# A change to a kernel

A Trainium2 kernel in raw Bass. Each change is traced through the code before it is run; then its result is given, and at the end why.

## The inputs

From the reference program:

~~~python
D_MODEL = 1024
BATCH = 1
SEQ = 512
DEPTH = 1
CHUNK = 64
Q_BLOCK = 128
HEAD_DIM = 64
N_DIFF_HEADS = 4
N_SB_HEADS = 8
DIFF_WIDTH = N_DIFF_HEADS * 2 * HEAD_DIM
SB_WIDTH = N_SB_HEADS * HEAD_DIM
MIX_WIDTH = DIFF_WIDTH + SB_WIDTH
IN_WIDTH = 3 * MIX_WIDTH
D_FF = 4 * D_MODEL
ROPE_THETA = 10000.0
NORM_EPS = 1e-6
N_MOD = 6
DEPTH_2 = 2
N_MIXERS = 2
EXPAND = 2
D_INNER = EXPAND * D_MODEL
CONV_WIDTH = 31
CONV_IN_PROJ = 3 * D_INNER
RET_HEADS = 4
RET_QK_DIM = D_MODEL // RET_HEADS
RET_V_DIM = D_INNER // RET_HEADS
RET_IN_PROJ = 2 * RET_HEADS * RET_QK_DIM + 2 * D_INNER
CHUNK_2 = 128
ROPE_BASE = 10000.0
EPS = 1e-6
N_CONV_LAYERS = (DEPTH_2 + 1) // 2
N_RET_LAYERS = DEPTH_2 // 2
_first_inputs = second_inputs
_narrow_inputs = second_inputs
M_HEADS = 8
M_DQK = 64
M_DV = 128
M_QK = M_HEADS * M_DQK
M_V = M_HEADS * M_DV
M_CONV = 4
S_HEADDIM = 64
S_INNER = D_MODEL
S_HEADS = S_INNER // S_HEADDIM
S_GROUPS = 4
S_STATE = 128
S_CONV = 4
D_FF_3 = 2752
FFN_CONV = 3
def setup_inputs(seed=0):
    out = dict(first_inputs(seed))
    for name, value in second_inputs(seed + 1).items():
        if name != "x":
            out[name + "_2"] = value
    for name, value in third_inputs(seed + 2).items():
        if name != "x":
            out[name + "_3"] = value
    return out
def setup_inputs(seed=0):
    import zlib
    import numpy as np
    out = dict(_drawn_inputs(seed))
    spreads = {}
    factors = {'mix_norm_g': 3.235, 'lambda_q1': 5.858, 'lambda_k2': 8.0, 'diff_subln_g': 4.43}
    for name, (base, spread) in spreads.items():
        noise = np.random.default_rng([zlib.crc32(name.encode()), seed]).standard_normal(out[name].shape)
        drawn = base * np.exp(spread * noise) if base else spread * noise
        out[name] = __import__('jax').numpy.asarray(drawn.astype(out[name].dtype))
    for name, factor in factors.items():
        out[name] = (out[name] * factor).astype(out[name].dtype)
    return out
~~~

## The kernel

This version passes the check below. Parts that the changes do not touch are left out, as marked.

~~~python
import math
from contextlib import ExitStack, contextmanager
import concourse.bass as bass
import numpy as np
from concourse import mybir
F32 = mybir.dt.float32
F32R = mybir.dt.float32r
I32 = mybir.dt.int32
ALU = mybir.AluOpType
ACT = mybir.ActivationFunctionType
AX_X = mybir.AxisListType.X
ds = bass.ds
P = 128
S = 512
NB = S // P
D = 1024
KC = D // P
TW = 256
# ... lines 19 to 23 left out
CONV_K = 31
# ... lines 25 to 32 left out
EXP_AND_LOG = "natural_log_exp_and_others"
# ... lines 34 to 72 left out
    for _ in range(3):
# ... lines 74 to 82 left out
def col(st, name, c, rows=P):
# ... lines 84 to 86 left out
def sems(nc, ctx, prefix, names):
# ... lines 88 to 99 left out
        self.ctx, self.programs, self.inner = ctx, {}, []
# ... lines 101 to 111 left out
    ctx = ExitStack()
    met, = sems(nc, ctx, name, "met")
    part = Part(ctx)
# ... lines 115 to 122 left out
    part.follow = follow
    return part
def zeroing(steps, passed=None):
    part = Part(ExitStack())
    done = [s for step in steps if isinstance(step, Part) for s in SEMS_OF.get(id(step.ctx), [])]
    @part.sync
    def _(sp):
        if passed:
            sp.wait_ge(*passed)
        for s in done:
            sp.sem_clear(s)
# ... lines 134 to 141 left out
    for n, part in enumerate(parts):
        before = meeting(nc, f"{name}{n}")
        for engine in ("sync", "gpsimd"):
# ... lines 145 to 152 left out
        def _(sp):
            for s in FINISHED:
                sp.sem_clear(s)
        for part in parts:
# ... lines 157 to 160 left out
    for part in parts:
        for p in [part] + part.inner:
            p.ctx.close()
    FINISHED[:] = CURRENT
    CURRENT.clear()
# ... lines 166 to 176 stand in the diff
        nonlocal r
        n = vec.shape[0]
        st.col0[name] = r
        full = n // P
        at = 0
# ... lines 182 to 214 left out
    part, beside_weights, columns, lam_part = (Part(c) for c in (ctx, *(ExitStack() for _ in range(3))))
    part.c_act = c_act
    part.first_turned = turned, 1
    @part.sync
    def _(sp):
        sp.dma_start(xt, t["x"][0].rearrange("(b p) n -> p b n", p=P)).then_inc(x_in, 16)
    @part.scalar
    def _(act):
        act.dma_start(st.small[:, 8:8 + KC], t["c"][0].rearrange("(k p) -> p k", p=P)).then_inc(c_in, 16)
        act.dma_start(st.squares[:, 0:2, :].rearrange("p s n -> p (s n)"), t["squares"][:, 0:2 * P]).then_inc(squares_in, 16)
        act.wait_ge(cleared, 1)
        for dst, src in first_moves:
            act.dma_start(dst, src).then_inc(first_rows_in, 16)
# ... lines 228 to 233 stand in the diff
    def small_loads(sp):
        sp.dma_start(st.squares[:, 2:, :].rearrange("p s n -> p (s n)"), t["squares"][:, 2 * P:]).then_inc(others_in, 16)
        for n, name in enumerate(("lambda_q1", "lambda_k1", "lambda_q2", "lambda_k2")):
            sp.dma_start(lam[:, n, :], t[name].to_broadcast([P, 64])).then_inc(lam_in, 16)
    @beside_weights.scalar
    def _(act):
        for dst, src in other_moves:
            act.dma_start(dst, src).then_inc(rows_in, 16)
        act.dma_start(st.inv_freq[:, :], t["inv_freq"]).then_inc(heads_in, 16)
        for n, (name, h) in enumerate((("m_i_bias_3", M_HEADS), ("m_f_bias_3", M_HEADS),
                                       ("s_dt_bias_3", S_HEADS), ("s_a_log_3", S_HEADS))):
            act.dma_start(st.heads[0:h, n:n + 1], t[name].rearrange("a h -> h a")).then_inc(heads_in, 16)
        act.dma_start(st.skip_row[:, :], t["s_d_3"].to_broadcast([P, S_HEADS])).then_inc(heads_in, 16)
    @lam_part.scalar
    def _(act):
        act.wait_ge(lam_done, 1)
        act.activation(st.small[:, 2:4], st.small[:, 0:2], ACT.Exp).then_inc(lam_done, 1)
    @part.gpsimd
    def _(pool):
        pool.memset(rows.rearrange("p s n -> p (s n)"), 0.0).then_inc(cleared, 1)
    @part.tensor
    def _(pe):
        pe.wait_ge(squares_in, 16)
        pe.wait_ge(x_in, 16)
        for c in range(KC):
            if c >= 4:
                pe.wait_ge(x_out, c - 3)
# ... lines 261 to 263 left out
        pe.wait_ge(first_rows_in, 16 * len(first_moves))
        pe.transpose(st.PS[:, 7, 0:P], rows[:, 0, :], st.ident).then_inc(turned, 1)
    @part.vector
    def _(dve):
        for e, c in st.eps.items():
            ins = dve.memset(c, e)
        ins.then_inc(params_out, 1)
    @columns.tensor
    def _(pe):
        pe.wait_ge(rows_in, 16 * len(other_moves))
        for s in range(1, 8):
            mm = pe.transpose(st.PS[:, 4 + (s - 1) // 4, (s - 1) % 4 * P:(s - 1) % 4 * P + used[s]],
                              rows[0:used[s], s, :], st.ident[0:used[s], 0:used[s]])
        mm.then_inc(turned, 1)
    @columns.scalar
    def _(act):
        act.wait_ge(turned, 2)
        act.activation(st.params[:, P:5 * P], st.PS[:, 4, :], ACT.Copy)
        act.activation(st.params[:, 5 * P:n_rows], st.PS[:, 5, 0:tail_rows], ACT.Copy).then_inc(params_out, 1)
    @columns.vector
    def _(dve):
        dve.wait_ge(heads_in, 16 * n_heads)
        skips = st.skip_row.rearrange("p (c h) -> p h c", h=2)
        for half in range(2):
            rows_of = slice(64 * half, 64 * half + 64)
            dve.tensor_copy(st.skip[rows_of, :], skips[rows_of, half, :])
    @lam_part.vector
    def _(dve):
        dve.wait_ge(others_in, 16)
        for k, name in enumerate(("ident", "causal_neg", "strict_neg")):
# ... lines 294 to 298 left out
        dve.tensor_reduce(st.small[:, 0:1], lam[:, 4, :], AX_X, ALU.add)
        dve.tensor_reduce(st.small[:, 1:2], lam[:, 5, :], AX_X, ALU.add).then_inc(lam_done, 1)
        dve.wait_ge(lam_done, 2)
        dve.tensor_tensor(st.small[:, 4:5], st.small[:, 3:4], st.small[:, 2:3], ALU.subtract)
# ... lines 303 to 315 stand in the diff
        nc, ctx, "ada", "asked added by_pe later_added later_summed")
    first = 2 * D // TW
# ... lines 318 to 324 stand in the diff
    part, credits, rest, later_v = (Part(c) for c in (ctx, *(ExitStack() for _ in range(3))))
    assert later % N == 0
    def load(sp, slot, s, turn, c0):
        sp.wait_ge(free[s], turn + 1)
        sp.sem_inc(asked, 1)
        sp.dma_start(slot, w[:, :, ds(c0, TW)]).then_inc(landed[s], 16)
    @part.sync
    def _(sp):
        for n in range(first):
            load(sp, SLOT(n % N), n % N, n // N, n * TW)
        sp.wait_ge(free[0], rounds + 1)
    def second_slot_free(sp):
        sp.wait_ge(free[1], rounds + 1)
    def load_later(sp, n):
        if n < 2:
            sp.wait_ge(free[2 + n], rounds + 1)
        load(sp, LATER_SLOT(n % N), n % N, n // N + rounds, (first + n) * TW)
    @credits.gpsimd
    def _(pool):
        for s in range(N):
            pool.nop().then_inc(free[s], 1)
    @part.tensor
    def _(pe):
        column = lambda n, b: st.PS[:, 6, 2 * n + b:2 * n + b + 1]
# ... lines 349 to 357 stand in the diff
            for b in range(2):
                for k in range(KC):
                    mm = pe.matmul(column(n, b), SLOT(n % N)[:, k, b * P:(b + 1) * P], silu_c[:, k:k + 1],
                                   start=(k == 0), stop=(k == KC - 1))
# ... lines 362 to 377 stand in the diff
            if k < 2:
                dve.tensor_scalar(a, tile[:, k, :], silu_c[:, k:k + 1], None, ALU.mult)
            else:
                dve.scalar_tensor_tensor(a, tile[:, k, :], silu_c[:, k:k + 1], a, ALU.mult, ALU.add)
            if k % 2 and k < KC - 1:
                dve.drain()
    @part.vector
    def _(dve):
# ... lines 386 to 394 stand in the diff
        dve.drain()
        g = st.params[:, st.col0[name]:st.col0[name] + KC]
        dve.scalar_tensor_tensor(st.gain[:, norm * KC:(norm + 1) * KC],
                                 st.mod[:, 24 * norm + 8:24 * norm + 16], 1.0, g, ALU.add, ALU.mult)
    @rest.vector
    def _(dve):
        dve.wait_ge(*first_turned)
        dve.tensor_copy(st.params[:, 0:P], st.PS[:, 7, 0:P])
        dve.wait_ge(by_pe, 1)
        dve.drain()
        bias_and_gain(dve, 0, 2 * KC, 0, "mix_norm_g")
    @later_v.vector
    def _(dve):
        dve.drain()
        with dve.Fori(0, later // N) as i:
            for s in range(N):
                dve.wait_ge(landed[s], i * 16 + 16 * (rounds + 1))
                even = later_sums[:, ds(i * N + s, 1), :]
                accumulate(dve, LATER_SLOT(s)[:, :, :], even.rearrange("p a n -> p (a n)"), odd_sum)
                dve.drain().then_inc(free[s], 1)
                dve.tensor_tensor(even.rearrange("p a n -> p (a n)"), even.rearrange("p a n -> p (a n)"), odd_sum, ALU.add)
                dve.drain().then_inc(later_added, 1)
    def sum_later(n0, n1):
        sums_of = Part(ExitStack())
        @sums_of.tensor
        def _(pe):
            pe.wait_ge(later_added, n1)
            for n in range(n0, n1):
                for b in range(2):
                    mm = pe.matmul(st.PS[:, 6, 2 * (first + n) + b:2 * (first + n) + b + 1],
                                   later_sums[:, n, b * P:(b + 1) * P], st.ones[:, 0:1], start=True, stop=True)
            mm.then_inc(later_summed, 1)
# ... lines 427 to 431 left out
    def _(dve):
        dve.wait_ge(later_summed, len(later_pe))
        bias_and_gain(dve, 2 * KC, 5 * KC, 1, "ffn_norm_g")
    part.second_slot_free = second_slot_free
    first_slot_read = free[0], rounds + 1 + later // N
    return credits, part, rest, load_later, later_v, later_pe, later_end, first_slot_read
def last_modulation_parts(nc, st, t, name, memory_free):
    ctx = ExitStack()
    N, first = D // TW, 5 * D // TW
    landed = sems(nc, ctx, name, " ".join(f"landed{n}" for n in range(N)))
    added, summed = sems(nc, ctx, name, "added summed")
    SLOT = lambda n: st.spare[:, (4 * n + 8) % 16:(4 * n + 8) % 16 + 4, :].rearrange("p c (h n) -> p (c h) n", h=2)
    sums = st.A[:, 16:18, :].rearrange("p c (h n) -> p (c h) n", h=2)
    odd = st.extra[:, 0, 0:TW]
    silu_c = st.small[:, 8:8 + KC]
    column = lambda n, b: st.PS[:, 7, 2 * (first + n) + b:2 * (first + n) + b + 1]
    w = t["ada_w"][0].rearrange("(k p) n -> p k n", p=P)
    def load(sp):
# ... lines 450 to 452 left out
    def add_up(dve, n):
# ... lines 454 to 470 left out
    part = Part(ctx)
    @part.vector
    def _(dve):
        dve.wait_ge(summed, 1)
        a, b = 5 * KC, 6 * KC
        dve.tensor_tensor(st.mod[:, a:b], st.PS[:, 7, a:b],
                          st.params[:, st.col0["ada_b"] + a:st.col0["ada_b"] + b], ALU.add)
        dve.drain()
    return part, load, add_up, sum_up
def norm_part(nc, st, name, src, width, eps, gain, shift=None, out=None, split=None, centre=False,
              silu=False, times=None, tmp=None, scratch=None, src_ready=None, banks=(4, 5), banks_free=None):
    ctx = ExitStack()
    n = len(src)
    squared, added, rstd_in, scaled = sems(nc, ctx, name, "squared added rstd scaled")
    total, centred = sems(nc, ctx, name, "total centred") if centre else [None, None]
    silued, timed = sems(nc, ctx, name, "silued timed") if silu else [None] * 2
    hi_in, lo_in = sems(nc, ctx, name, "hi lo") if split else [None, None]
    scratch = st.spare[:, 0:6, :] if scratch is None else scratch
    mean, rstd = (scratch[:, k, :] for k in (4, 5))
    NSQ = 4
    TOTAL, SUMSQ = (st.PS[:, k, :] for k in banks)
# ... lines 492 to 494 left out
    part = Part(ctx)
    part.out_ready = lambda c: (scaled, c + 1)
    part.ready = lambda k: (lo_in, k + 1)
# ... lines 498 to 510 left out
    def _(act):
# ... lines 512 to 523 left out
        act.activation(rstd, sq[:, 0, :], ACT.Exp, scale=-0.5).then_inc(rstd_in, 1)
        def hi(c):
            if times:
                act.wait_ge(timed, c + 1)
            if shift and not silu and not out:
                act.activation(split[0][c], y[c], ACT.Identity, bias=shift[c]).then_inc(hi_in, 1)
            else:
                act.activation(split[0][c], y[c], ACT.Copy).then_inc(hi_in, 1)
        LAG = 3 if silu else 0
        for c in range(n + LAG):
            if c < n and (silu or split or shift_after):
                act.wait_ge(scaled, c + 1)
                if silu:
                    act.activation(y[c], y[c], ACT.Silu, bias=shift[c]).then_inc(silued, 1)
# ... lines 538 to 543 left out
    def _(dve):
# ... lines 545 to 551 left out
        dve.wait_ge(rstd_in, 1)
        b_folded = shift and not silu and not out
        def lo(c):
            dve.wait_ge(hi_in, c + 1)
            dve.scalar_tensor_tensor(split[1][c], y[c], shift[c] if b_folded else 0.0,
                                     split[0][c].bitcast(F32), ALU.add, ALU.subtract).then_inc(lo_in, 1)
        MULT, LO = 2, (5 if times else 3)
        dve.drain()
        for c in range(n + LO):
            if c < n:
                dve.scalar_tensor_tensor(y[c], src[c], gain[c], rstd, ALU.mult, ALU.mult).then_inc(scaled, 1)
            if times and 0 <= c - MULT < n:
                dve.wait_ge(silued, c - MULT + 1)
                dve.tensor_tensor(y[c - MULT], y[c - MULT], times[c - MULT], ALU.mult).then_inc(timed, 1)
# ... lines 566 to 592 stand in the diff
            act.wait_ge(scaled, c + 1)
            act.activation(hi[c], y[c % 2], ACT.Identity, bias=shift[c]).then_inc(hi_in, 1)
    @apply.vector
    def _(dve):
        def low(c):
            dve.wait_ge(hi_in, c + 1)
            dve.scalar_tensor_tensor(lo[c], y[c % 2], shift[c], hi[c].bitcast(F32),
                                     ALU.add, ALU.subtract).then_inc(lo_in, 1)
        dve.wait_ge(rstd_in, 1)
        dve.drain()
        for c in range(KC + 2):
            if c >= 2:
                low(c - 2)
# ... lines 606 to 612 stand in the diff
        self.shift, self.inner = shift, inner
        self.ctx = ExitStack()
        (self.raw_hi, self.raw_lo, self.squared, self.added, self.total, self.rstd_in, self.made, self.hi_in,
         self.lo_in) = sems(
            nc, self.ctx, name, "raw_hi raw_lo squared added total rstd made hi lo")
        self.shift_total, self.last_total = (1, 2) if shift else (None, 1)
        self.first_made = KC + 1
        if inner:
            self.mixed, self.gained, self.rescaled = sems(nc, self.ctx, name, "mixed gained rescaled")
        A = st.A
# ... lines 623 to 625 left out
        self.acc = [A[:, scratch + k, :] for k in range(n)]
# ... lines 627 to 629 left out
        self.sums = [st.PS[:, 6 + k, :] for k in range(n)]
        self.rstd = st.PS[:, 6, :]
        self.scales = [1.0] if not inner else [None, 1.0]
        src_seg.after = self.after_tile
        self.part = Part(self.ctx)
# ... lines 635 to 644 left out
    def scalar(self, act):
        st, X = self.st, self.st.X
        def squares(c):
            act.wait_ge(*self.src.result_ready(c))
            if not self.inner and 3 <= c < 6:
                act.wait_ge(self.added, c - 2)
            if self.inner and 2 <= c < 6:
                act.wait_ge(self.added, c - 1)
# ... lines 653 to 674 left out
        act.activation(self.rstd, self.acc[0], ACT.Exp, scale=-0.5).then_inc(self.rstd_in, 1)
# ... lines 676 to 702 left out
    def vector(self, dve):
        st, X = self.st, self.st.X
# ... lines 705 to 746 left out
        st = self.st
# ... lines 748 to 763 left out
class CentredNorm:
    EARLY, HALF = 6, 2
    def __init__(self, nc, st, name, src_seg, eps, gain, bias, split=None, pre=None, scratch=None):
        self.st, self.src, self.gain, self.bias, self.split, self.pre = st, src_seg, gain, bias, split, pre
        self.eps = eps * pre[1] if pre else eps
        self.ctx = ExitStack()
# ... lines 770 to 777 left out
        scratch = st.spare if scratch is None else scratch
        spare = lambda k: scratch[:, k, :]
        bank = lambda k: st.PS[:, k, :]
# ... lines 781 to 783 left out
        self.TOTAL, self.SUMSQ, self.REST = bank(4), bank(5), bank(7)
# ... lines 785 to 787 left out
        self.rstd = bank(7) if split else spare(11)
        src_seg.after = self.after_tile
        src_seg.within = self.within_tile
        self.sums_at, self.squares_at, self.squares_within = (5, None, 0) if pre else (3, 7, 3)
        self.at = (0, 0) if pre else (0, 1)
        self.part = Part(self.ctx)
# ... lines 794 to 802 left out
    def after_tile(self, dve, i, p):
        X = self.st.X
# ... lines 805 to 830 left out
        pe.matmul(self.SUMSQ, self.st.ones, self.sq[c], start=(c == 0 and not self.pre),
                  stop=(c == KC - 1)).then_inc(self.summed, 1)
    def tensor(self, pe):
        X, ones = self.st.X, self.st.ones
# ... lines 835 to 851 left out
    def scalar(self, act):
        st, X = self.st, self.st.X
# ... lines 854 to 869 left out
        act.activation(self.pivot, self.TOTAL, ACT.Copy, scale=1.0 / (self.EARLY * P)).then_inc(self.pivot_in, 1)
# ... lines 871 to 884 left out
        act.activation(self.rstd, self.sq[0], ACT.Exp, scale=-0.5).then_inc(self.rstd_in, 1)
# ... lines 886 to 896 left out
    def second_half(self, pool):
        X = self.st.X
# ... lines 899 to 902 left out
    def vector(self, dve):
        X = self.st.X
# ... lines 905 to 938 left out
def split_part(nc, st, name, src, hi, lo):
    ctx = ExitStack()
    made, hi_in, lo_in = sems(nc, ctx, name, "made hi lo")
    part = Part(ctx)
    part.ready = lambda k: (lo_in, k + 1)
    @part.scalar
    def _(act):
        act.wait_ge(made, 1)
        for c in range(len(src)):
            act.activation(hi[c], src[c], ACT.Copy).then_inc(hi_in, 1)
    @part.vector
    def _(dve):
        dve.drain().then_inc(made, 1)
        for c in range(len(src)):
            dve.wait_ge(hi_in, c + 1)
            dve.tensor_tensor(lo[c], src[c], hi[c].bitcast(F32), ALU.subtract).then_inc(lo_in, 1)
# ... lines 955 to 958 left out
        self.halves = halves
# ... lines 960 to 986 left out
        at = [q for q, ph in enumerate(self.phases) if ph.dve]
        return i * len(at) + (self.post0 + at.index(p) + 1)
    def staged_at(self, i, p):
        at = [q for q, ph in enumerate(self.phases) if ph.stages]
        return i * len(at) + (self.stage0 + at.index(p) + 1)
    def made_at(self, i, p):
        at = [q for q, ph in enumerate(self.phases) if ph.halves]
# ... lines 994 to 1004 left out
def tiles(w, rhs, n, col0, act=None, dve=None, **more):
    order, halves = more.pop("order", None), more.pop("halves", None)
# ... lines 1007 to 1033 left out
def keep_busy(pe, st, bank, n):
    for _ in range(n):
        pe.matmul(bank[:, 0:P], st.ones, st.ident, start=True, stop=True)
def weights_sems(nc, name):
    ctx = ExitStack()
    return ctx, sems(nc, ctx, name, "landed0 landed1 acc_free0 acc_free1 split_done multiplied staged posted "
                                    "taken asked made rounded pair_split bank_done")
def weights_part(st, ctx, weight_sems, steps):
# ... lines 1042 to 1066 left out
        before = sum((g.base + q) % 2 == slot for q in range(p))
# ... lines 1068 to 1078 left out
    def among_products(pe, g, j, ks):
# ... lines 1080 to 1086 left out
        hi, lo = g.rhs
# ... lines 1088 to 1101 left out
        ins = ph.act(act, acc_of(slot if g.own_banks else 0), i, p)
# ... lines 1103 to 1114 left out
    part = Part(ctx)
    part.inner = [g for g in steps if isinstance(g, Part)]
# ... lines 1117 to 1143 left out
    def _(dve):
        def seg(g):
# ... lines 1146 to 1150 left out
            for t, turn, slot, i, p in seg_tiles(dve, g):
# ... lines 1152 to 1163 left out
                if ph.halves:
                    ins.then_inc(made, 1)
                    hi, lo = (h[:, ds(i * 4 + (2 * p + g.chunk0), 2), :] for h in ph.halves)
# ... lines 1167 to 1177 left out
    def _(pool):
        pool.nop().then_inc(split_done, SLOTS)
        pool.nop().then_inc(multiplied, SLOTS)
        def seg(g):
            full, rem = divmod(g.rows, P)
            parts = [(P, slice(0, full))] + ([(rem, slice(full, full + 1))] if rem else [])
            for t, turn, slot, i, p in seg_tiles(pool, g, peel=g.beside is not None):
# ... lines 1185 to 1187 left out
                cols = g.width_of(p)
# ... lines 1189 to 1207 left out
    def _(pe):
# ... lines 1209 to 1226 left out
        def seg(g):
# ... lines 1228 to 1233 left out
            for t, turn, slot, i, p in seg_tiles(pe, g):
# ... lines 1235 to 1239 left out
                hi, lo = g.rhs
# ... lines 1241 to 1243 left out
                cols = g.width_of(p)
# ... lines 1245 to 1337 left out
def to_chunks(st, c0, func=ACT.Copy, scale=1.0, step=4):
# ... lines 1339 to 1353 left out
def add_to_x(st, gate=None, x_scale=1.0):
# ... lines 1355 to 1366 left out
def rope_parts(nc, st, t, tables_free, groups=((0, 4, 1), (5, 2, 6), (3, 7))):
    ctx = ExitStack()
# ... lines 1369 to 1376 left out
    def _(sp):
        sp.wait_ge(*tables_free)
        sp.dma_start(st.spare[:, 0:2, :], t["rope"]).then_inc(tables_in, 16)
    def group(chunks_of):
        part = Part(ExitStack())
        @part.tensor
        def _(pe):
            for c in chunks_of:
                n = ORDER.index(c)
                if BANK[n] in BANK[:n]:
                    pe.wait_ge(by_sin, max(k for k in range(n) if BANK[k] == BANK[n]) + 1)
                pe.matmul(ROTATED(c), st.sq["rot"], st.A[:, c, :], start=True, stop=True).then_inc(rotated, 1)
# ... lines 1389 to 1402 left out
    ctx = ExitStack()
    (scored, maxed, exped, weighted, turned, wt_copied, summed, squared, ss_in, rstd_in, head_out) = sems(
        nc, ctx, "diff", "scored maxed exped weighted turned wt_copied summed squared ss rstd head_out")
    z_in, logged, sp_in, joined, suffixed, a_in, pv_done, pair_out, opened, hi_in, lo_in = sems(
        nc, ctx, "stick", "z logged softplus joined suffixed a pv pair_out opened hi lo")
    later_of, first_of = (lambda h: 2 * h + 1), (lambda h: 2 * h + 2)
    DH, SH, scale = DIFF_W // P, 8, 64 ** -0.5
# ... lines 1410 to 1413 left out
    cols = lambda n: st.cols[:, 16 * (n % 2):16 * (n % 2) + 16]
# ... lines 1415 to 1427 left out
    part = Part(ctx)
    part.ready = lambda k: (lo_in, SPLIT.index(k) + 1)
    part.all_split = lo_in, KC
    part.k_order = SPLIT
    part.first_head_done = head_out, 1
# ... lines 1433 to 1697 left out
    def _(pool):
        for h in range(SH - 1):
            pool.wait_ge(sp_in, later_of(h))
            if h:
                pool.wait_ge(suffixed, first_of(h - 1))
            pool.tensor_tensor(JOINED, area(SP, 1, 2), area(SP, 2), ALU.add)
            pool.drain()
            pool.tensor_tensor(JOINED[:, P:2 * P], JOINED[:, P:2 * P], area(SP, 3), ALU.add).then_inc(joined, 1)
    return part
def rotary_parts(nc, st, t, memory_free, chunk_ready):
    ctx = ExitStack()
# ... lines 1709 to 1714 left out
    def _(sp):
        sp.wait_ge(*memory_free)
        sp.dma_start(posi, t["positions_2"].to_broadcast([P, S])).then_inc(pos_in, 16)
    @sines.scalar
    def _(act):
        act.wait_ge(angled, 1)
        act.activation(sin, ang, ACT.Sin)
        act.activation(half_sin, ang, ACT.Sin, scale=0.5).then_inc(sine, 1)
# ... lines 1723 to 1732 left out
        for part in TWO_PI:
# ... lines 1734 to 1758 left out
    ctx = ExitStack()
    decay_in, scored, decayed, pv_done, copied, squared, added, ss_in, rstd_in, normed = sems(
        nc, ctx, "ret", "decay scored decayed pv copied squared added ss rstd normed")
# ... lines 1762 to 1766 left out
    part, release, loading = Part(ctx), Part(ExitStack()), Part(ExitStack())
    @loading.sync
    def _(sp):
        sp.wait_ge(*rotated)
        sp.dma_start(st.spare[:, 0:4, :], t["decay"]).then_inc(decay_in, 16)
# ... lines 1772 to 1855 left out
    def _(pe):
        pe.wait_ge(decayed, NB * RET_HEADS)
        pe.wait_ge(copied, NB * RET_HEADS)
    @release.scalar
    def _(act):
        act.wait_ge(normed, NB * RET_HEADS)
# ... lines 1862 to 1871 left out
    ctx = ExitStack()
# ... lines 1873 to 1875 left out
    part, rest = Part(ctx), Part(ExitStack())
# ... lines 1877 to 1907 left out
    def _(act):
        act.preload_act_table_set(EXP_AND_LOG)
        act.wait_ge(biased, 1)
        act.activation(t1, g_f, ACT.Abs)
        act.drain()
        act.activation(t1, t1, ACT.Exp, scale=-1.0)
        act.drain()
        act.activation(t1, t1, ACT.Ln, bias=1.0).then_inc(logged, 1)
        act.wait_ge(m_ready, 1)
        act.activation(floor, t2, ACT.Exp, scale=-1.0).then_inc(floor_in, 1)
    @rest.tensor
    def _(pe):
        pe.wait_ge(scanned, 1)
        pe.wait_ge(floor_in, 1)
        for n, rows in enumerate((g_i, floor)):
            for b in range(NB):
                at = (n * NB + b) * M_HEADS
                mm = pe.transpose(st.PS[:, 6, at:at + M_HEADS], rows[:, b * P:(b + 1) * P], st.ident[hs, hs])
        mm.then_inc(turned, 1)
    return part, rest
def mlstm_part(nc, st, beside, next_beside):
    ctx = ExitStack()
    (scored, spread, exped, weighted, pv_done, kept, squared, measured, rstd_in, scaled, turned, head_out) = sems(
        nc, ctx, "ml", "scored spread exped weighted pv kept squared measured rstd scaled turned head_out")
# ... lines 1932 to 1937 left out
    SS, T, LN, R, FLOOR = (table(k) for k in range(5))
    at = lambda b: slice(b * P, S)
# ... lines 1940 to 1944 left out
    part = Part(ctx)
# ... lines 1946 to 2104 left out
    ctx = ExitStack()
    biased, logged, rate_in, dt_in, summed, ended, decayed, turned, free, cols_in = sems(
        nc, ctx, "steps", "biased logged rate dt summed ended decayed turned free cols")
# ... lines 2108 to 2110 left out
    part, rest = Part(ctx), Part(ExitStack())
# ... lines 2112 to 2139 left out
    def _(dve):
        dve.wait_ge(turned, 1)
        dve.tensor_scalar(st.cols[:, 0:64], st.PS[:, 6, 0:64], -1.0, None, ALU.mult)
        dve.tensor_copy(st.cols[:, 64:128], st.PS[:, 6, 64:128])
        dve.tensor_copy(st.spare[:, 9, 64:192], st.PS[:, 6, 128:256])
        dve.drain().then_inc(cols_in, 1)
# ... lines 2146 to 2153 left out
        act.activation(t1, t1, ACT.Exp, scale=-1.0)
        act.drain()
        act.activation(t1, t1, ACT.Ln, bias=1.0).then_inc(logged, 1)
# ... lines 2157 to 2162 left out
    def _(pe):
        pe.wait_ge(dt_in, 1)
        pe.wait_ge(summed, 1)
        pe.wait_ge(decayed, 1)
        for n, rows in enumerate((total, dt, grown, left)):
            for b in range(NB):
                mm = pe.transpose(st.PS[:, 6, 64 * n + 16 * b:64 * n + 16 * b + 16], rows[:, b * P:(b + 1) * P],
                                  st.ident[hs, hs])
        mm.then_inc(turned, 1)
    return part, rest
def mamba_inputs_part(nc, st, name, first, x_ready, banks_free):
    ctx = ExitStack()
    turned, scaled = sems(nc, ctx, name, "turned scaled")
    XT = st.A[:, 0:8, :].rearrange("p (b c) n -> p b (c n)", b=NB)
    dt = st.cols[:, 64:128].rearrange("p (b h) -> p b h", b=NB)
    part = Part(ctx)
    part.done = (scaled, 4)
    @part.tensor
    def _(pe):
        pe.wait_ge(*banks_free)
        for c in range(first, first + 4):
            pe.wait_ge(*x_ready(c))
            for b in range(NB):
                mm = pe.transpose(st.PS[:, 4 + c % 4, b * P:(b + 1) * P], st.A[:, 16 + c, b * P:(b + 1) * P], st.ident)
            mm.then_inc(turned, 1)
    @part.vector
    def _(dve):
        for c in range(first, first + 4):
            dve.wait_ge(turned, c - first + 1)
            dve.tensor_tensor(XT[:, :, c * P:(c + 1) * P].rearrange("p b (r n) -> p b r n", r=2),
                              st.PS[:, 4 + c % 4, :].rearrange("p (b r n) -> p b r n", b=NB, r=2),
                              dt[:, :, 2 * c:2 * c + 2].unsqueeze(3).to_broadcast([P, NB, 2, 64]),
                              ALU.mult).then_inc(scaled, 1)
    return part
def mamba_parts(nc, st, b_ready, c_ready, x_done, beside):
    ctx = ExitStack()
# ... lines 2199 to 2214 left out
    sums = lambda h: st.PS[:, (6, 7, 4, 5)[h] if h < 4 else 2 + h % 2, :]
# ... lines 2216 to 2219 left out
    turn, front, kept_early, last_input, part = (Part(c) for c in (*(ExitStack() for _ in range(4)), ctx))
# ... lines 2221 to 2238 left out
    def _(pe):
        pe.wait_ge(*x_done)
        for g in range(S_GROUPS):
            pe.wait_ge(*b_ready(g))
        for b in range(NC):
            for g in range(S_GROUPS):
                mm = pe.transpose(st.PS[:, 4 + b, g * P:(g + 1) * P], st.A[:, 24 + g, b * P:(b + 1) * P], st.ident)
            mm.then_inc(bt_in, 1)
        pe.matmul(st.PS[:, 7, 0:64], st.ident[:, P - 1:P].to_broadcast([P, P]), st.spare[:, 9, 64:128],
                  start=True, stop=True).then_inc(end_in, 1)
    @turn.scalar
    def _(act):
        for b in range(NC):
            act.wait_ge(bt_in, b + 1)
            act.activation(BT[b], st.PS[:, 4 + b, :], ACT.Copy).then_inc(bt_kept, 1)
        act.wait_ge(end_in, 1)
        act.activation(st.spare[:, 9, 192:256], st.PS[:, 7, 0:64], ACT.Copy).then_inc(dec_in, 1)
# ... lines 2256 to 2259 left out
    def _(pool):
        pool.wait_ge(*x_done)
        for b in range(NC - 1):
            decayed_input(pool, b)
    @last_input.gpsimd
    def _(pool):
        pool.wait_ge(s_in, 1)
        decayed_input(pool, NC - 1)
    @kept_early.scalar
    def _(act):
        act.wait_ge(s_in, 1)
        act.activation(STATE[0], S_NEW, ACT.Copy).then_inc(state_in, 1)
        for g in range(2):
            act.wait_ge(cb_in, g + 1)
            act.activation(st.A[:, 24 + g, :], scores(g), ACT.Copy).then_inc(kept, 1)
# ... lines 2275 to 2416 left out
def group_norm_parts(nc, st, src, gain, hi, lo, src_ready):
    ctx = ExitStack()
    squared, ss_in, rstd_in, scaled, hi_in, done = sems(nc, ctx, "gn", "squared ss rstd scaled hi done")
    SQ = lambda c: st.spare[:, 8 + c, :]
    squares, part = Part(ctx), Part(ExitStack())
    part.ready = lambda k: (done, k + 1)
    @squares.scalar
    def _(act):
        for c in range(8):
            act.wait_ge(*src_ready(c))
            act.activation(SQ(c), src[c], ACT.Square).then_inc(squared, 1)
    @part.tensor
    def _(pe):
        pe.wait_ge(squared, 8)
        for g in range(S_GROUPS):
            pe.matmul(st.PS[:, 4 + g, :], st.ones, SQ(2 * g), start=True, stop=False)
            pe.matmul(st.PS[:, 4 + g, :], st.ones, SQ(2 * g + 1), start=False, stop=True).then_inc(ss_in, 1)
    @part.scalar
    def _(act):
        act.preload_act_table_set(EXP_AND_LOG)
        for g in range(S_GROUPS):
            act.wait_ge(ss_in, g + 1)
            act.activation(SQ(2 * g), st.PS[:, 4 + g, :], ACT.Ln, bias=st.eps_col(1e-6), scale=1.0 / (2 * P))
            act.drain()
            act.activation(SQ(2 * g), SQ(2 * g), ACT.Exp, scale=-0.5).then_inc(rstd_in, 1)
        for c in range(8):
            act.wait_ge(scaled, c + 1)
            act.activation(hi[c], src[c], ACT.Copy).then_inc(hi_in, 1)
# ... lines 2445 to 2456 left out
class LastNorm:
    def __init__(self, nc, st, t, out, seg, eps, gain, gain_row, bias_row, rows_free):
        self.st, self.t, self.out, self.seg, self.eps, self.gain = st, t, out, seg, eps, gain
# ... lines 2460 to 2491 left out
    def x_in(self, c):
# ... lines 2493 to 2547 left out
    def add(self, dve, acc, c):
        X = self.st.X[:, c, :]
# ... lines 2550 to 2665 left out
def conv_module_steps(nc, st, w, rhs, rescale):
# ... lines 2667 to 2672 left out
    sums = st.PS[:, 4:8, :]
# ... lines 2674 to 2677 left out
    BESIDE = len(PROD)
    LAST = 3
    DIAGONAL = range(BESIDE + 1, BESIDE + 9, 2)
    diagonal = lambda b, n: st.spare[:, 7 + b, n * P:(n + 1) * P]
# ... lines 2682 to 2693 left out
    def act_products(e, i, p, posted, begins=2):
        e.wait_ge(half_in, i * 2 + (p // 3 + 1))
        for n in range(begins):
            for b in range(2):
# ... lines 2698 to 2700 left out
                e.activation(sums[:, 2 * (k % 2) + b, :], U[:, b, k:k + S], ACT.Identity,
                             bias=param(st, "conv_dw_b_2", i * 4 + (2 * (p // 3) + b)) if n == 0 else 0.0,
# ... lines 2703 to 2767 left out
    def conv_last(e, i, p):
# ... lines 2769 to 2771 left out
        even, odd = ([k for k in range(BESIDE + 2, CONV_K) if k % 2 == n and k not in DIAGONAL] for n in range(2))
# ... lines 2773 to 2807 left out
def conv_norm_parts(nc, st, name, src, eps, gain, shift, times, split, conv_in):
# ... lines 2809 to 2818 left out
    TOTAL, SUMSQ, REST = st.PS[:, 0, :], st.PS[:, 1, :], st.PS[:, 2, :]
    pivot, logs = st.spare[:, 7, :], st.spare[:, 12, :]
    pivot_v, offset, rstd, square_mean = (st.PS[:, k, :] for k in range(3, 7))
# ... lines 2822 to 2854 left out
    def _(act):
# ... lines 2856 to 2875 left out
        def hi(c):
# ... lines 2877 to 3042 left out
def program(nc, t, out):
# ... lines 3044 to 3049 left out
    with ctx:
# ... lines 3051 to 3081 left out
        st.eps = {1e-6: misc[:, 2:3], 1e-5: misc[:, 3:4], 1e-5 * 1e-6: misc[:, 4:5]}
        st.eps_col = lambda e: st.eps[e]
        st.sq = {n: st.squares[:, k, :] for k, n in enumerate(CONST_SQ)}
        st.ident, st.ones = st.sq["ident"], st.sq["ones"]
# ... lines 3086 to 3088 left out
        X = chunks(st.X, 0, KC)
        H, B = (st.Hh, st.Hl), (st.Bh, st.Bl)
        halves = lambda pair: (chunks(pair[0], 0, KC), chunks(pair[1], 0, KC))
        both = (chunks(st.Hh, 0, 8) + chunks(st.Bh, 0, 8), chunks(st.Hl, 0, 8) + chunks(st.Bl, 0, 8))
        pcols = lambda name, n, first=0: [col(st, name, first + c) for c in range(n)]
        mcols = lambda k: [st.mod[:, 8 * k + c:8 * k + c + 1] for c in range(KC)]
        gcols = lambda k: [st.gain[:, 8 * k + c:8 * k + c + 1] for c in range(KC)]
# ... lines 3096 to 3105 stand in the diff
            dv = wide_tiles(w_in, H, 1, 1024, to_tokens(tokens(8, 4)))
            sq = tiles(w_in, H, 2, 1536, act=to_chunks(st, 12, scale=0.125))
            sk = tiles(w_in, H, 2, 2048, act=to_chunks(st, 16))
            sv = wide_tiles(w_in, H, 1, 2560, to_tokens(tokens(20, 4)))
# ... lines 3110 to 3112 left out
            dq.beside_load = lambda sp, i, p: mod_products.second_slot_free(sp) if p == 0 else [small_loads(sp), *(load_later(sp, n) for n in beside[1])]
            dq.by_pairs = True
            dq.kept_busy = 8
            rope_tables, rope, rope_done = rope_parts(nc, st, t, slot_read)
# ... lines 3117 to 3123 stand in the diff
            part = Part(ExitStack())
            @part.vector
            def _(dve):
                vector_halves(st, dve, st.mod[:, 24:32])
                a, b = (st.col0[name] for name in ("final_norm_g", "conv_norm_2"))
                dve.tensor_tensor(st.gain_3_4[:, 0:KC], st.params[:, a:a + KC], st.params[:, b:b + KC], ALU.mult)
                dve.tensor_scalar(st.gain_3_4[:, KC:2 * KC], st.params[:, a:a + KC], D ** -0.5, None, ALU.mult)
# ... lines 3131 to 3133 left out
        def second_steps(attention, done):
            w_out = tiles(t["w_out"][0], H, 4, 0, dve=add_to_x(st, st.mod[:, 16:24]), ready=attention.ready)
            w_out.k_order = attention.k_order
            norm2 = EarlyNorm(nc, st, "n2", w_out, 1e-6, gcols(1), halves(H), shift=mcols(3))
# ... lines 3138 to 3161 left out
            def rescale(pool):
                pool.wait_ge(norm4.rstd_in, 3)
                for c in range(KC):
                    pool.wait_ge(norm4.gained, c + 1)
                    pool.tensor_tensor(st.X[:, c, :], st.X[:, c, :], rstd3, ALU.mult).then_inc(norm4.rescaled, 1)
# ... lines 3167 to 3206 left out
        def third_steps():
# ... lines 3208 to 3212 left out
            def to_parts(e, acc, i, p):
# ... lines 3214 to 3216 left out
                hi = st.Bh[:, ds(i * 4 + 2 * p, 2), :]
# ... lines 3218 to 3273 left out
                def _(act):
                    for j, x in enumerate(waiting):
                        act.activation(st.A[:, 2 * j:2 * j + 2, :], x, ACT.Sigmoid)
                    act.drain()
# ... lines 3278 to 3309 left out
                def _(act):
                    for b in range(2):
                        act.activation(held_z[b], held_z[b], ACT.Silu).then_inc(activated, 1)
                @part.vector
                def _(dve):
                    for b in range(2):
                        dve.wait_ge(activated, b + 1)
                        y = st.A[:, 16 + b, :]
                        dve.tensor_tensor(y, y, held_z[b], ALU.mult).then_inc(times, 1)
# ... lines 3319 to 3359 left out
~~~

## The check

Each version is built for the chip and then run in the instruction-level simulator with its race detector on. The run must end, and the outputs must be finite and agree with the reference within bounds. A version can fail by a data race, a semaphore race, a deadlock, NaN or inf, wrong values, a read of memory that it has not written, or a refusal by the build. The simulator fills memory that was never written with NaN and refuses most reads of bytes that still belong to an earlier tile.

## Change 1, to the kernel above

~~~diff
--- before.py
+++ after.py
@@ -166,11 +166,12 @@
 def load_parts(nc, st, t):
     ctx = ExitStack()
     (cleared, lam_in, heads_in, rows_in, x_in, turned, params_out, xt_turned, x_out,
-     lam_done, c_in, c_act, squares_in, first_rows_in, others_in) = sems(
+     lam_done, c_in, c_act, squares_in, first_rows_in, others_in, rstd_in) = sems(
         nc, ctx, "ld", "cleared lam_in heads_in rows_in x_in turned params_out xt_turned x_out lam_done c_in c_act "
-                 "squares_in first_rows_in others_in")
+                 "squares_in first_rows_in others_in rstd")
     rows = st.A[:, 22:24, :].rearrange("p c (s n) -> p (c s) n", s=4)
     xt = st.A[:, 2:10, :].rearrange("p (b c) n -> p b (c n)", b=NB)
+    squares_of, logs, rstd = (st.cols[:, n * NB:(n + 1) * NB] for n in range(3))
     lam = st.extra[:, 1, :].rearrange("p (v n) -> p v n", n=64)
     moves, r, st.col0 = [], 0, {}
     def place(name, vec):
@@ -228,6 +229,16 @@
         silu_c = st.small[:, 8:8 + KC]
         act.wait_ge(c_in, 16)
         act.activation(silu_c, silu_c, ACT.Silu).then_inc(c_act, 1)
+        act.wait_ge(x_in, 16)
+        for b in range(NB):
+            act.activation(st.A[:, 10 + 2 * b:12 + 2 * b, :].rearrange("p c n -> p (c n)"), xt[:, b, :], ACT.Square,
+                           accum_out=squares_of[:, b:b + 1])
+        act.preload_act_table_set(EXP_AND_LOG)
+        act.drain()
+        act.wait_ge(params_out, 1)
+        act.activation(logs, squares_of, ACT.Ln, bias=st.eps_col(1e-6), scale=1.0 / D)
+        act.drain()
+        act.activation(rstd, logs, ACT.Exp, scale=-0.5).then_inc(rstd_in, 1)
         for c in range(KC):
             act.wait_ge(xt_turned, c + 1)
             act.activation(st.X[:, c, :], st.PS[:, c % 4, :], ACT.Copy).then_inc(x_out, 1)
@@ -303,13 +314,15 @@
         dve.drain()
         dve.tensor_scalar(st.neg_lam, st.small[:, 4:5], -LAMBDA_INIT, None, ALU.add)
         dve.tensor_scalar(st.subln, col(st, "diff_subln_g", 0), 1.0 - LAMBDA_INIT, None, ALU.mult)
-    part.eps_in = params_out, 1
+    part.rstd, part.rstd_in = rstd, (rstd_in, 1)
+    part.ident_in = squares_in, 16
+    part.x_copied = x_out, KC
     return part, small_loads, beside_weights, columns, lam_part
-def modulation_parts(nc, st, t, c_act, first_turned, norm_sum):
+def modulation_parts(nc, st, t, c_act, first_turned, rstd_rows, diagonals):
     ctx = ExitStack()
     SLOT = lambda s: st.raw_slot(s) if s < 2 else LATER_SLOT(s - 2)
     LATER_SLOT = lambda s: st.spare[:, 4 * s:4 * s + 4, :].rearrange("p c (h n) -> p (c h) n", h=2)
-    N, BY_PE = 4, (2, 5)
+    N, BY_PE, WARM = 4, (2, 5), 6
     landed = sems(nc, ctx, "ada", " ".join(f"landed{s}" for s in range(N)))
     free = sems(nc, ctx, "ada", " ".join(f"free{s}" for s in range(N)))
     asked, added, by_pe, later_added, later_summed = sems(
@@ -318,7 +331,8 @@
     later = 5 * D // TW - first
     rounds, by_dve = first // N, [n for n in range(first) if n not in BY_PE]
     silu_c = st.small[:, 8:8 + KC]
-    sums = st.A[:, 24:24 + len(by_dve), :].rearrange("p c (h n) -> p (c h) n", h=2)
+    sums = st.A[:, 24:24 + len(by_dve) // 2, :].rearrange("p c (h n) -> p (c h) n", h=2)
+    odds = st.A[:, 27:27 + len(by_dve) // 2, :].rearrange("p c (h n) -> p (c h) n", h=2)
     later_sums = st.A[:, 24:32, :].rearrange("p c (h n) -> p (c h) n", h=2)
     odd_sum = st.extra[:, 0, 0:TW]
     w = t["ada_w"][0].rearrange("(k p) n -> p k n", p=P)
@@ -349,9 +363,8 @@
         def add_up(k):
             pe.wait_ge(added, k + 1)
             for b in range(2):
-                for odd in range(2):
-                    mm = pe.matmul(column(by_dve[k], b), sums[:, 2 * k + odd, b * P:(b + 1) * P],
-                                   st.ones[:, 0:1], start=(odd == 0), stop=(odd == 1))
+                mm = pe.matmul(column(by_dve[k], b), sums[:, k, b * P:(b + 1) * P], st.ones[:, 0:1],
+                               start=True, stop=True)
             return mm
         def whole(n):
             pe.wait_ge(landed[n % N], 16 * (n // N) + 16)
@@ -362,16 +375,14 @@
             mm.then_inc(free[n % N], 1)
         pe.wait_ge(c_act, 1)
         whole(BY_PE[0])
-        for c in range(KC // 2):
-            norm_sum(pe, c)
-        add_up(0)
-        for c in range(KC // 2, KC):
-            norm_sum(pe, c)
-        add_up(1)
+        rstd_rows(pe)
+        for k in range(3):
+            add_up(k)
         whole(BY_PE[1])
-        for k in range(2, len(by_dve)):
-            mm = add_up(k)
-        mm.then_inc(by_pe, 1)
+        for k in range(3, len(by_dve) - 1):
+            add_up(k)
+        keep_busy(pe, st, st.PS[:, 4, :], WARM)
+        add_up(len(by_dve) - 1).then_inc(by_pe, 1)
     def accumulate(dve, tile, even, odd):
         for k in range(KC):
             a = odd if k % 2 else even
@@ -386,9 +397,11 @@
         dve.wait_ge(c_act, 1)
         for k, n in enumerate(by_dve):
             dve.wait_ge(landed[n % N], 16 * (n // N) + 16)
-            accumulate(dve, SLOT(n % N), sums[:, 2 * k, :], sums[:, 2 * k + 1, :])
-            dve.drain().then_inc(added, 1)
-            dve.sem_inc(free[n % N], 1)
+            accumulate(dve, SLOT(n % N), sums[:, k, :], odds[:, k, :])
+            dve.drain().then_inc(free[n % N], 1)
+            dve.tensor_tensor(sums[:, k, :], sums[:, k, :], odds[:, k, :], ALU.add).then_inc(added, 1)
+            if k == 1:
+                diagonals(dve)
     def bias_and_gain(dve, a, b, norm, name):
         dve.tensor_tensor(st.mod[:, a:b], st.PS[:, 6, a:b],
                           st.params[:, st.col0["ada_b"] + a:st.col0["ada_b"] + b], ALU.add)
@@ -566,27 +579,25 @@
             if split and c >= LO:
                 lo(c - LO)
     return part
-def first_norm_parts(nc, st, src, eps, gain, shift, hi, lo, scratch, eps_in):
+def first_norm_parts(nc, st, src, load, gain, shift, hi, lo, scratch):
     ctx = ExitStack()
-    squared, added, rstd_in, scaled, hi_in, lo_in = sems(nc, ctx, "n1", "squared added rstd scaled hi lo")
-    sums, apply = Part(ctx), Part(ExitStack())
-    SUMSQ, rstd = st.PS[:, 5, :], st.PS[:, 5, :]
+    diagonal, rstd_in, scaled, hi_in, lo_in = sems(nc, ctx, "n1", "diagonal rstd scaled hi lo")
+    apply = Part(ctx)
+    rstd = st.PS[:, 5, :]
     y = [st.PS[:, 4, :], st.PS[:, 7, :]]
-    def norm_sum(pe, c):
-        pe.wait_ge(squared, c + 1)
-        pe.matmul(SUMSQ, st.ones, scratch[:, c % 4, :], start=(c == 0), stop=(c == KC - 1)).then_inc(added, 1)
-    @sums.scalar
-    def _(act):
-        act.drain()
-        for c in range(KC):
-            if c >= 4:
-                act.wait_ge(added, c - 3)
-            act.activation(scratch[:, c % 4, :], src[c], ACT.Square).then_inc(squared, 1)
-        act.wait_ge(added, KC)
-        act.wait_ge(*eps_in)
-        act.activation(scratch[:, 0, :], SUMSQ, ACT.Ln, bias=st.eps_col(eps), scale=1.0 / D)
-        act.drain()
-        act.activation(rstd, scratch[:, 0, :], ACT.Exp, scale=-0.5).then_inc(rstd_in, 1)
+    at = lambda b: scratch[:, b * P:(b + 1) * P]
+    def diagonals(dve):
+        dve.wait_ge(*load.ident_in)
+        dve.wait_ge(*load.rstd_in)
+        for b in range(NB):
+            ins = dve.tensor_scalar(at(b), st.ident, load.rstd[:, b:b + 1], None, ALU.mult)
+        ins.then_inc(diagonal, 1)
+    def rstd_rows(pe):
+        pe.wait_ge(*load.x_copied)
+        pe.wait_ge(diagonal, 1)
+        for b in range(NB):
+            mm = pe.matmul(rstd[:, b * P:(b + 1) * P], st.ones, at(b), start=True, stop=True)
+        mm.then_inc(rstd_in, 1)
     @apply.scalar
     def _(act):
         for c in range(KC):
@@ -606,7 +617,7 @@
                 dve.drain()
             if c < KC:
                 dve.scalar_tensor_tensor(y[c % 2], src[c], gain[c], rstd, ALU.mult, ALU.mult).then_inc(scaled, 1)
-    return sums, apply, norm_sum, lambda k: (lo_in, k + 1)
+    return apply, diagonals, rstd_rows, lambda k: (lo_in, k + 1)
 class EarlyNorm:
     def __init__(self, nc, st, name, src_seg, eps, gain, split, shift=None, inner=None, scratch=19):
         self.nc, self.st, self.src, self.eps, self.gain, self.split = nc, st, src_seg, eps, gain, split
@@ -3096,10 +3107,10 @@
         tokens = lambda a, n: st.A[:, a:a + n, :].rearrange("p (b c) n -> p b (c n)", b=NB)
         def first_steps():
             load, small_loads, beside_weights, columns, lam_part = load_parts(nc, st, t)
-            norm_sums, norm1, norm_sum, norm1_ready = first_norm_parts(
-                nc, st, X, 1e-6, gcols(0), mcols(0), *halves(H), st.A[:, 16:22, :], load.eps_in)
+            norm1, diagonals, rstd_rows, norm1_ready = first_norm_parts(
+                nc, st, X, load, gcols(0), mcols(0), *halves(H), st.A[:, 18, :])
             slots_free, mod_products, mod_rest, load_later, mod_later, mod_sums, mod_end, slot_read = modulation_parts(
-                nc, st, t, load.c_act, load.first_turned, norm_sum)
+                nc, st, t, load.c_act, load.first_turned, rstd_rows, diagonals)
             w_in = t["w_in"][0]
             dq = tiles(w_in, H, 2, 0, act=to_chunks(st, 0), ready=norm1_ready)
             dk = tiles(w_in, H, 2, 512, act=to_chunks(st, 4))
@@ -3117,7 +3128,7 @@
             sv.amid_wide = {(0, 3): rope[1].programs.pop("tensor"), (1, 0): mod_sums[3].programs.pop("tensor"),
                             (1, 1): rope[2].programs.pop("tensor")}
             attention = attention_part(nc, st, rope_done, *halves(H))
-            return (slots_free, load, norm_sums, mod_products, mod_rest), [
+            return (slots_free, load, mod_products, mod_rest), [
                 norm1, lam_part, mod_later, dq, beside_weights, dk, dv, mod_sums[0], columns, sq, mod_sums[1], sk, rope_tables, mod_sums[2], rope[0], sv,
                 rope[1], rope[2], mod_end, attention]
         def shift_columns():
~~~

### Trace

1. Hunks in order.
   - `load_parts`: adds semaphore `rstd`, and `squares_of`, `logs`, `rstd` on `st.cols` columns 0:4, 4:8, 8:12.
   - Scalar queue of `load`: four Square passes over `xt` into A[10:18] with `accum_out`, a table preload, then Ln and Exp.
   - Return: `rstd`, `rstd_in`, `ident_in`, `x_copied` replace `eps_in`.
   - `modulation_parts`: `sums` shrinks to A[24:27], `odds` takes A[27:30], `WARM` is 6.
   - `add_up`: one matmul per half instead of two.
   - Tensor order: `rstd_rows`, regrouped `add_up`, `keep_busy` on bank 4.
   - Vector: add of even and odd halves, `free` moved onto the drain, `diagonals` at k == 1.
   - `first_norm_parts`: the sums part goes; `diagonals` and `rstd_rows` use A[18] and bank 5.
   - `first_steps`: new wiring, `norm_sums` removed.

2. Square passes. `xt` is A[2:10]; ACT does `act.wait_ge(x_in, 16)` first. For b = 0 the output is A[10:12], for b = 3 A[16:18]; each rearranged view is [128, 1024], matching `xt[:, b, :]`. `rows` is A[22:24] and the diagonal scratch A[18], so nothing overlaps. The squares themselves are never read.

3. Does Ln read the sums too early? `act.drain()` stands between the four accumulating passes and `act.activation(logs, squares_of, ACT.Ln, ...)`, and another drain stands before Exp. All 12 columns are written before being read: accumulators 0:4, logs 4:8, rstd 8:12. The eps column is guarded by `act.wait_ge(params_out, 1)`, whose first increment is the Vector memset in `load`. The second increment, in `columns.scalar`, is later on ACT itself and cannot meet this wait. The preload names the set with both exp and ln; Silu and Square precede it.

4. Does this delay close a cycle? ACT needs c_in, x_in and the memsets, none of which needs the later Tensor or Vector work. It then runs the copies with `xt_turned`. Tensor transposes at c = 4 need x_out 1 and at c = 7 need x_out 4, each from copies whose transposes were issued earlier. Tensor reaches `rstd_rows` after `whole(2)` and waits for x_out 8 and diagonal 1. Vector reaches `diagonals` after n = 0 and n = 1, which need c_act, landed[0] and landed[1], and then ident_in and rstd_in from ACT. No arrow comes back from Tensor to Vector here, so no cycle.

5. Slot turns. `by_dve` is [0, 1, 3, 4, 6, 7]. The k = 3 trip uses slot 0 at turn 1: its load needs free[0] >= 2, one credit plus the k = 0 drain. `whole(5)` uses slot 1, needing free[1] >= 2, from the k = 1 drain, which precedes `diagonals`. Slot 2 at n = 6 needs `whole(2)`, already run. Every slot still gets one increment per use, so `rounds + 1` is unchanged.

6. Is `free` released too soon now that the add follows? `accumulate` reads the slot; `dve.drain().then_inc(free...)` waits for those. The later add reads only `sums` and `odds`, and the same drain closes its read-after-write. It increments `added` itself, so Tensor sees a finished sum.

7. Sizes: 6 entries of 256 fit 3 chunks of 512; `sums` ends at A[27], `odds` begins there and ends at A[30]. Later, `later_sums` rewrites A[24:30] on Vector. Could Tensor still be reading `sums`? `rest.vector` waits `by_pe`, set by the final `add_up`, and precedes `later_v`.

8. `add_up` runs k = 0, 1, 2, then 3, 4 from `range(3, 5)`, then 5: all six. Each matmul has start and stop in its own column of bank 6. A start clears written bits across the bank, not data, as the Trainium skill's PSUM page says; no group is open when another starts, because `whole` finishes its eight-step groups unbroken. Values therefore stay.

9. `diagonals`: ident guarded by `ident_in` (squares_in 16), rstd by `rstd_in`. The operand is a [128, 1] SBUF pointer, output A[18] columns b*128 to b*128+128. The fourth operation carries the increment; the Trainium skill calls the Vector queue strict FIFO, so all four are covered by the last one's completion.

10. `rstd_rows`: ones.T times diag gives rstd of token j in every partition, so bank 5 holds the broadcast row for tokens b*128 + j, matching the `(b p)` layout of x. Four starts write disjoint columns. Tensor already waited squares_in in `load`, and `add_up` uses `st.ones` too. The increment is on the last matmul, and matmuls complete in order.

11. The removed block waited `added` and `eps_in`, and, since its squares followed the X copies on ACT, gave Vector an order after those copies. What now orders `src[c]` reads in `apply`? `pe.wait_ge(*load.x_copied)` precedes the matmuls that raise `rstd_in`, and `apply.vector` waits `rstd_in`. The order holds through Tensor.

12. Banks. `keep_busy` writes bank 4 columns 0:128 before the last `add_up`. Vector first writes y[0] in bank 4 after `by_pe`, so no collision. Bank 7 is read in `rest` before y[1] is written, on the same engine with drains between. Bank 5 is read by Vector only after `rstd_in`; each scaling takes one PSUM input, SBUF X the other.

13. Reuse of A[10:18] and A[18]: the later projections follow `norm1`, whose Vector start is after rstd, hence after the squares and the diagonal matmuls. ACT's own writes follow its drain.

14. Semaphores: `n1` drops from six to five, `ld` gains one, total equal. `apply` now owns `ctx`, and `norm1` stands in the step list; `part.inner` collects Parts there. The caller that unpacks the tuple of four is in left-out lines; a line that fixes five is not shown.

15. Weighing: no fault found. The riskiest access is the Vector read of X with the bank 5 broadcast, closed by `pe.wait_ge(*load.x_copied)`. Residual doubt lies in unseen users of `st.cols` and the clearing helper. The forecast is a pass.

Verdict before the run: it passes the check (chance of passing: 82 in 100).

### Result

The version passed the check. It also gave the right result on a Trainium2 chip.

## Why change 1 passed

A near version failed with a data race:

~~~text
PsumBankConflict: PSUM bank conflict (core 0): PE WRITE(PS) and the earlier Activation READ(PS) both use PSUM bank 0, partitions 0-31, and nothing orders them: the earlier instruction is Activation instruction #23 and engine PE is only synchronized with Activation instructions through #22.
Prior Instruction I-142 : ACT Activation wait:S[ld_xt_turned]>=5 out=[dt.float32@X_set+2048:[[4096, 128], [1, 512]]] in=[dt.float32@PS_set:[[4096, 128], [1, 512]], 0, 1, 0] func=ActivationFunctionType.Copy  update:S[ld_x_out]++1
[cut]
~~~

From that version to this one:

~~~diff
--- before.py
+++ after.py
@@ -317,4 +317,5 @@
     part.rstd, part.rstd_in = rstd, (rstd_in, 1)
     part.ident_in = squares_in, 16
+    part.x_copied = x_out, KC
     return part, small_loads, beside_weights, columns, lam_part
 def modulation_parts(nc, st, t, c_act, first_turned, rstd_rows, diagonals):
@@ -593,4 +594,5 @@
         ins.then_inc(diagonal, 1)
     def rstd_rows(pe):
+        pe.wait_ge(*load.x_copied)
         pe.wait_ge(diagonal, 1)
         for b in range(NB):
~~~

The weak place is PSUM banks 0 to 3. The last four copies, `act.activation(st.X[:, c, :], st.PS[:, c % 4, :], ACT.Copy)` for c = 4 to 7, read them, while Tensor's own `pe.wait_ge(x_out, c - 3)` reaches only x_out 4 at c = 7, that is, copies 0 to 3.

In the kernel before the change `norm_sum` closed the gap. Its `pe.wait_ge(squared, c + 1)` waits for a square that ACT issues after all eight copies. The change deletes it. `pe.wait_ge(diagonal, 1)` is no substitute: the diagonals need `rstd_in`, which ACT now raises before its copy loop.

`part.x_copied = x_out, KC` and `pe.wait_ge(*load.x_copied)` restore the order: x_out 8 means every copy has completed.

The near version lacks exactly these two lines. Its message shows the copy waiting `ld_xt_turned` >= 5, writing X at +2048 (chunk 4) and reading bank 0, with PE synchronized only through ACT instruction #22 where #23 is the copy. The PE writer is cut from the message; it is a later bank 0 write, since `rstd_rows` writes bank 5.

The deciding rule, that two engines on one bank and quadrant must be ordered, is in the message and on the Trainium skill's PSUM page, which adds that the hardware does not arbitrate such accesses.

The trace in hindsight. The forecast was right. Step 11 decided it: it asked what the removed block had ordered and found `pe.wait_ge(*load.x_copied)`. It tested only Vector's reads of X, though. The near version's message concerns Tensor reusing bank 0, which step 12 leaves out: it covers banks 4, 5 and 7 only. Step 11's list of removed waits also omits `pe.wait_ge(squared, c + 1)`, the one that protected the banks.

Step 14's unpacking of the four-part tuple and step 15's doubt over other users of `st.cols` and over the clearing helper rested on left-out lines; the pass settles them for the check, and the correct chip result agrees.

To carry over. When a change removes matmuls whose waits came after another engine's PSUM reads, check which wait now keeps the later matmuls off every bank those reads use, the last trips of the copy loop included. A wait on a value that engine now produces before its copies does not cover them.
